# A change to a kernel

A Trainium2 kernel in Tile for eight cores. Each change is traced through the code before it is run; then its result is given, and at the end why.

## The inputs

From the reference program:

~~~python
D_MODEL = 1024
BATCH = 1
SEQ = 512
DEPTH = 2
HEAD_DIM = 64
N_HEADS_A = D_MODEL // (2 * HEAD_DIM)
N_HEADS_B = D_MODEL // (2 * HEAD_DIM)
N_KV_B = N_HEADS_B // 4
N_HEADS_C = D_MODEL // HEAD_DIM
WINDOW_B = 128
DILATION_PAIRS = ((128, 1), (512, 4), (2048, 16))
BLOCK = 128
D_FF = 4 * D_MODEL
EPS = 1e-6
EVEN_IN_WIDTH = 3 * N_HEADS_A * HEAD_DIM + N_HEADS_B * HEAD_DIM + 2 * N_KV_B * HEAD_DIM
EVEN_MIX_WIDTH = (N_HEADS_A + N_HEADS_B) * HEAD_DIM
ODD_IN_WIDTH = 3 * N_HEADS_C * HEAD_DIM + N_HEADS_C
ODD_MIX_WIDTH = N_HEADS_C * HEAD_DIM
kernel_name = "hybrid_dilated_swa_sink_fox_sqrelu"
_drawn_inputs = setup_float32
def setup_float32(seed: int = 0) -> dict:
    key = jax.random.key(0)
    ks = jax.random.split(key, 18)
    n_even = (DEPTH + 1) // 2
    n_odd = DEPTH // 2
    d = D_MODEL
    def nrm(k, shape, fan_in):
        return jax.random.normal(k, shape, jnp.float32) * fan_in ** -0.5
    def gain(k, shape):
        return 1.0 + 0.02 * jax.random.normal(k, shape, jnp.float32)
    return {
        "x": jax.random.normal(ks[0], (BATCH, SEQ, d), jnp.float32),
        "g_mix": gain(ks[1], (DEPTH, d)),
        "g_mlp": gain(ks[2], (DEPTH, d)),
        "w_in_even": nrm(ks[3], (n_even, d, EVEN_IN_WIDTH), d),
        "a_q_gain": gain(ks[4], (n_even, HEAD_DIM)),
        "a_k_gain": gain(ks[5], (n_even, HEAD_DIM)),
        "b_q_gain": gain(ks[6], (n_even, HEAD_DIM)),
        "b_k_gain": gain(ks[7], (n_even, HEAD_DIM)),
        "b_sinks": 0.5 * jax.random.normal(ks[8], (n_even, N_HEADS_B), jnp.float32),
        "w_out_even": nrm(ks[9], (n_even, EVEN_MIX_WIDTH, d), EVEN_MIX_WIDTH),
        "w_in_odd": nrm(ks[10], (n_odd, d, ODD_IN_WIDTH), d),
        "b_forget": jax.random.uniform(ks[11], (n_odd, N_HEADS_C), jnp.float32, 2.0, 6.0),
        "c_q_gain": gain(ks[12], (n_odd, HEAD_DIM)),
        "c_k_gain": gain(ks[13], (n_odd, HEAD_DIM)),
        "w_out_odd": nrm(ks[14], (n_odd, ODD_MIX_WIDTH, d), ODD_MIX_WIDTH),
        "w_up": nrm(ks[15], (DEPTH, d, D_FF), d),
        "w_down": nrm(ks[16], (DEPTH, D_FF, d), D_FF),
    }
def setup_float32(seed=0):
    import zlib
    import numpy as np
    out = dict(_drawn_inputs(seed))
    spreads = {}
    factors = {'g_mix': 4.632,
     'a_q_gain': 8.0,
     'a_k_gain': 8.0,
     'b_q_gain': 8.0,
     'b_k_gain': 8.0,
     'c_q_gain': 8.0,
     'c_k_gain': 8.0,
     'b_sinks': 64.0}
    for name, (base, spread) in spreads.items():
        noise = np.random.default_rng([zlib.crc32(name.encode()), seed]).standard_normal(out[name].shape)
        drawn = base * np.exp(spread * noise) if base else spread * noise
        out[name] = __import__('jax').numpy.asarray(drawn.astype(out[name].dtype))
    for name, factor in factors.items():
        out[name] = (out[name] * factor).astype(out[name].dtype)
    return out
def setup_inputs():
    return {k: jnp.asarray(v).astype(jnp.bfloat16) for k, v in setup_float32(0).items()}
~~~

## The kernel

This version passes the check below.

~~~python
import math
import numpy as np
import ml_dtypes
from concourse import bass, mybir
ALL = ("core_a", "core_b", "hbm")
F32 = mybir.dt.float32
BF = mybir.dt.bfloat16
FP = mybir.dt.float16
FR = mybir.dt.float32r
ALU = mybir.AluOpType
AF = mybir.ActivationFunctionType
EPS = 1e-6
NEG = -1.0e30
BIG = 3.0e38
def input_shard_spec():
    return {
        "g_mlp": (None, ALL),
        "w_out_even": (None, None, ALL),
        "w_out_odd": (None, None, ALL),
        "w_up": (None, None, ALL),
        "w_down": (None, ALL, None),
    }
def _tables():
    p = np.arange(128)[:, None]
    ta = np.full((8, 128, 512), NEG, np.float32)
    tb = np.full((8, 128, 256), NEG, np.float32)
    da = 384 + p - np.arange(512)[None, :]
    db = 128 + p - np.arange(256)[None, :]
    mult = np.zeros(da.shape)
    mult += (da >= 0) & (da <= 128)
    mult += (da >= 0) & (da % 4 == 0) & (da <= 512)
    mult += (da >= 0) & (da % 16 == 0) & (da <= 2048)
    ok = mult > 0
    okb = (db >= 0) & (db < 128)
    slopes = 2.0 ** (-8.0 * np.arange(1, 17) / 16)
    for c in range(8):
        ta[c][ok] = (np.log(np.maximum(mult, 1)) - slopes[8 + c] * da)[ok]
        tb[c][okb] = (-slopes[c] * db)[okb]
    return ta, tb
def _consts():
    c = np.zeros((128, 896), np.float32)
    c[:, 0:128] = np.eye(128)
    c[0:64, 128:192] = 1.0
    c[64:128, 192:256] = 1.0
    q, k = np.arange(128)[:, None], np.arange(128)[None, :]
    c[:, 256:384] = np.where(k > q, NEG, 0.0)
    c[:, 384:512] = np.where(q <= k, 1.0, 0.0)
    c[:, 512:896] = 1.0
    return c.astype(ml_dtypes.bfloat16)
def kernel(tc, ins, outs):
    nc = tc.nc
    out = outs[0]
    ta_np, tb_np = _tables()
    ta_d = nc.inline_tensor(ta_np, name="tab_a")
    tb_d = nc.inline_tensor(tb_np, name="tab_b")
    cst_d = nc.inline_tensor(_consts(), name="cst")
    G = [list(range(8))]
    with tc.sbuf_pool(name="sb", bufs=1) as sb, tc.psum_pool(name="ps", bufs=1) as ps:
        def T(shape, dt, name):
            return sb.tile(shape, dt, name=name)
        def W(shape, dt, tag, bufs):
            return sb.tile(shape, dt, name=tag, tag=tag, bufs=bufs)
        def mm():
            return ps.tile([128, 512], F32, name="mm", tag="mm", bufs=3)
        def sc():
            return ps.tile([128, 512], F32, name="sc", tag="sc", bufs=3)
        def tp(dt=BF):
            return ps.tile([128, 8, 128], dt, name="sc", tag="sc", bufs=3)
        def sm():
            return ps.tile([128, 512], F32, name="sm", tag="sm", bufs=2)
        x = ins["x"][0]
        xt = W([128, 4, 1024], BF, "big", 1)
        cst = T([128, 896], BF, "cst")
        rows = T([16, 128], BF, "rows")
        nc.sync.dma_start(out=rows[0:8, :], in_=ins["g_mix"][0].rearrange("(a b) -> a b", a=8))
        nc.scalar.dma_start(out=cst[:, 0:256], in_=cst_d[:, 0:256])
        for t in range(2):
            nc.scalar.dma_start(out=xt[:, t, :], in_=x[t * 128:(t + 1) * 128, :])
        nc.scalar.preload_act_table_set("natural_log_exp_and_others")
        pid = nc.sync.partition_id()
        ident = cst[:, 0:128]
        bdones = cst[:, 128:256]
        maskneg = cst[:, 256:384]
        trione = cst[:, 384:896]
        w0 = W([128, 8, 384], BF, "win", 1)
        we = ins["w_in_even"][0].rearrange("(kt p) n -> p kt n", p=128)
        kv = nc.s_assert_within(pid >> 2, 0, 1, skip_runtime_bounds_check_because="the core index is below 8")
        def load_w0(*sl):
            for lo, off in sl:
                nc.sync.dma_start(out=w0[:, :, lo:lo + 64], in_=we[:, :, bass.ds(off, 64)])
        rows2 = T([16, 128], BF, "rows2")
        sinkr = T([128, 1], BF, "sinkr")
        TA = T([128, 512], F32, "TA")
        TB = T([128, 256], F32, "TB")
        ta_src = ta_d[bass.ds(pid, 1)].rearrange("a p k -> (a p) k")
        load_w0((0, pid * 64), (64, pid * 64 + 1536))
        nc.sync.dma_start(out=rows2[2:3, :], in_=ins["g_mix"][1:2, bass.ds(pid * 128, 128)])
        load_w0((128, pid * 64 + 512), (192, kv * 64 + 2048))
        nc.sync.dma_start(out=sinkr[:], in_=ins["b_sinks"][:, bass.ds(pid, 1)].partition_broadcast(128).rearrange("p a b -> p (a b)"))
        load_w0((256, pid * 64 + 1024), (320, kv * 64 + 2176))
        nc.sync.dma_start(out=TA[:, 256:512], in_=ta_src[:, 256:512])
        nc.sync.dma_start(out=TB[:], in_=tb_d[bass.ds(pid, 1)].rearrange("a p k -> (a p) k"))
        for t in range(2, 4):
            nc.sync.dma_start(out=xt[:, t, :], in_=x[t * 128:(t + 1) * 128, :])
        nc.sync.dma_start(out=TA[:, 0:256], in_=ta_src[:, 0:256])
        nc.gpsimd.dma_start(out=rows2[0:2, :], in_=ins["g_mlp"][:, :])
        for r, (a, b) in enumerate((("a_q_gain", "b_q_gain"), ("a_k_gain", "b_k_gain"))):
            nc.gpsimd.dma_start(out=rows2[3 + r:4 + r, 0:64], in_=ins[a][:, :])
            nc.gpsimd.dma_start(out=rows2[3 + r:4 + r, 64:128], in_=ins[b][:, :])
        for r, a in enumerate(("c_q_gain", "c_k_gain")):
            nc.gpsimd.dma_start(out=rows2[5 + r:6 + r, :].rearrange("a (o n) -> a o n", o=2), in_=ins[a][:, :].rearrange("a (o n) -> a o n", o=1).to_broadcast([1, 2, 64]))
        xc = T([128, 4, 128], BF, "xc")
        nc.sync.dma_start(out=xc[:], in_=x[:, bass.ds(pid * 128, 128)].rearrange("(t p) d -> p t d", p=128))
        wo0 = T([128, 8, 128], BF, "wo0")
        woe = ins["w_out_even"][0]
        for i in range(2):
            nc.sync.dma_start(out=wo0[i * 64:(i + 1) * 64], in_=woe[i * 512:(i + 1) * 512, :].rearrange("(r p) n -> p r n", p=64))
        wu, wd = [], []
        def load_mlp(l):
            u = T([128, 8, 512], BF, "wu0") if l == 0 else W([128, 8, 512], BF, "big", 1)
            d = T([128, 4, 1024], BF, "wd0") if l == 0 else W([128, 4, 1024], BF, "big2", 1)
            wu.append(u)
            wd.append(d)
            us_, ds_ = ins["w_up"][l].rearrange("(kt p) n -> p kt n", p=128), ins["w_down"][l].rearrange("(kt p) n -> p kt n", p=128)
            nu, nd = (8, 1) if l == 0 else (2, 1)
            return [(u[:, i:i + nu, :], us_[:, i:i + nu, :]) for i in range(0, 8, nu)] + \
                [(d[:, i:i + nd, :], ds_[:, i:i + nd, :]) for i in range(0, 4, nd)]
        later = []
        def feed(ap):
            if later:
                dst, src = later.pop(0)
                nc.gpsimd.tensor_copy(dst[:, 0, 0:1], ap)
                nc.sync.dma_start(out=dst, in_=src)
        first = load_mlp(0)
        nc.sync.dma_start(out=first[0][0], in_=first[0][1])
        nc.sync.dma_start(out=cst[:, 256:896], in_=cst_d[:, 256:896])
        epsb = T([128, 1], F32, "epsb")
        nc.vector.memset(epsb[:], EPS)
        eps2b = T([128, 1], F32, "eps2b")
        nc.vector.memset(eps2b[:], EPS * EPS)
        eps8 = T([8, 128], BF, "eps8")
        nc.vector.memset(eps8[:], EPS * 64.0 / 1024.0)
        wz = T([128, 256], BF, "wz")
        nc.vector.memset(wz[:], 0.0)
        onesc = T([128, 1], BF, "onesc")
        nc.vector.memset(onesc[:], 1.0)
        ones8 = T([8, 128], F32, "ones8")
        nc.vector.memset(ones8[:], 1.0)
        NH, HT = 2, 256
        yall = [[T([128, 8, HT], FP, f"yall{l}{h}") for h in range(NH)] for l in range(2)]
        x1all = [[T([128, 8, HT], BF, f"x1all{l}{h}") for h in range(NH)] for l in range(2)]
        prt = [[T([128, 8, HT], BF, f"prt{l}{h}") for h in range(NH - l)] for l in range(2)]
        ss1 = [[T([8, HT], FR, f"ss1_{l}{h}") for h in range(NH)] for l in range(2)]
        x2all = [T([128, 8, HT], FP, f"x2all{h}") for h in range(NH)]
        ss2 = [T([8, HT], FR, f"ss2_{h}") for h in range(NH)]
        oall = T([128, 2, 8, 128], BF, "oall")
        prc = [T([128, 8, 128], BF, f"prc{c}") for c in range(2)]
        oac = [T([128, 8, 128], BF, f"oac{c}") for c in range(2)]
        shared = [t[:] for t in (*yall[0], *yall[1], *x1all[0], *x1all[1], *prt[0], *prt[1],
                                 *ss1[0], *ss1[1], *x2all, *ss2, oall, *prc, *oac)]
        with tc.collective(replica_groups=G, shared_outs=shared, sems=len(shared)) as cc:
            sems = iter(cc.sems)
            def bcast(dst, src, **kw):
                s = next(sems)
                inc = cc.remote_dma_broadcast_einops(dst[:], src[:], remote_sem=s, **kw)
                cc.wait_inc(s, inc, acquire=[dst[:]])
            wr = W([128, 8, 256], FR, "wr", 1)
            wv = [W([128, 4, 128], FR, "us", 2) for _ in range(2)]
            gc = T([128, 16], F32, "gc")
            gsm = T([128, 8], F32, "gsm")
            gq = T([128, 2], F32, "gq")
            nsink = T([128, 1], F32, "nsink")
            bdr = T([128, 128], FR, "bdr")
            ones8r = T([8, 128], FR, "ones8r")
            identf = T([128, 128], F32, "identf")
            ident16 = T([128, 128], FP, "ident16")
            xres = [T([128, HT], F32, f"xres{h}") for h in range(NH)]
            xg = [T([128, HT], F32, f"xg{h}") for h in range(NH)]
            def gains_first():
                gp = tp()
                nc.tensor.transpose(gp[:, 0, 0:8], rows[0:8, :], ident[0:8, 0:8])
                nc.vector.tensor_copy(gsm[:], gp[:, 0, 0:8])
            def fold():
                for m in range(2):
                    for kt in range(8):
                        dst = wr[:, kt, m * 128:m * 128 + 128]
                        src = w0[:, kt, m * 128:m * 128 + 128]
                        if kt == 6:
                            nc.gpsimd.tensor_scalar(dst, src, gsm[:, kt:kt + 1], None, ALU.mult)
                        elif kt == 5:
                            nc.scalar.activation(dst, src, AF.Copy, scale=gsm[:, kt:kt + 1])
                        else:
                            with tc.issue_after(marks["evd", 0, 1].ins):
                                nc.vector.tensor_scalar(dst, src, gsm[:, kt:kt + 1], None, ALU.mult)
            def fold_v(kts, eng):
                for kt in kts:
                    eng.tensor_scalar(wv[kt // 4][:, kt % 4, :], w0[:, kt, 256:384], gsm[:, kt:kt + 1], None, ALU.mult)
            def gains_rest():
                gp = tp()
                nc.tensor.transpose(gp[:, 0, 0:7], rows2[0:7, :], ident[0:7, 0:7])
                nc.vector.tensor_copy(gc[:, 8:15], gp[:, 0, 0:7])
                marks["gq"] = nc.vector.tensor_scalar(gq[:], gc[:, 11:15:2], 0.125, None, ALU.mult)
                nc.vector.tensor_scalar(nsink[:], sinkr[:], -1.0, None, ALU.mult)
            def residual(h):
                r = tp()
                for i in range(2):
                    nc.tensor.transpose(r[:, i, :], xc[:, 2 * h + i, :], ident)
                nc.vector.tensor_copy(xres[h][:], r[:, 0:2, :])
                nc.gpsimd.tensor_scalar(xg[h][:], xres[h][:], gc[:, 8:9], None, ALU.mult)
            qT = [T([128, 512], (FR, FP)[l], f"qT{l}") for l in range(2)]
            kT = [T([128, 512], (FR, FP)[l], f"kT{l}") for l in range(2)]
            V = [T([128, 4, 128], FP, f"V{l}") for l in range(2)]
            rst0 = [T([128, 2], F32, f"rst{h}") for h in range(NH)]
            e0 = [T([128, 2], BF, f"e0{h}") for h in range(NH)]
            lhi = T([128, 4, 2], BF, "lhi")
            llo = T([128, 4, 2], BF, "llo")
            xT0 = [W([128, 8, HT], FR, "big2", 1)] + [[W([128, 4, HT], FR, n, 1) for n in ("ncum", "xw")]]
            marks = {}
            held = []
            def prep_t(h):
                for i in range(2):
                    for g in range(2):
                        p = ps.tile([128, 8, 128], BF, name="mm", tag="mm", bufs=3) if h == 0 and i + g == 2 else tp()
                        for k in range(4):
                            nc.tensor.transpose(p[:, 4 * i + k, :], xt[:, 2 * h + i, (4 * g + k) * 128:(4 * g + k + 1) * 128], ident)
                        dst = xT0[0][:, 4 * g:4 * g + 4, :] if h == 0 else xT0[1][g][:]
                        dst = dst[:, :, i * 128:(i + 1) * 128]
                        src = p[:, 4 * i:4 * i + 4, :]
                        if g == 0:
                            if h == 1:
                                with tc.issue_after(marks["ps"].ins):
                                    nc.vector.tensor_copy(dst, src)
                            else:
                                marks["evd", h, i] = nc.vector.tensor_copy(dst, src)
                        else:
                            marks["ev", h] = nc.scalar.copy(dst, src)
                        yield
            def prep_s(h):
                ssx = T([128, 2], F32, f"ssx{h}")
                for i in range(2):
                    junk = W([128, 8, HT], BF, "snd", 2)[:, 0:4, :].rearrange("p a b -> p (a b)")
                    m = None if h == i == 0 else marks["ev", 0] if h == 0 else marks["act", 1, 1] if i == 0 else marks["pt"]
                    if m is None:
                        nc.scalar.activation(junk, xt[:, 2 * h + i, :], AF.Square, accum_out=ssx[:, i:i + 1])
                    else:
                        with tc.issue_after(m.ins):
                            nc.scalar.activation(junk, xt[:, 2 * h + i, :], AF.Square, accum_out=ssx[:, i:i + 1])
                    yield
                nc.vector.tensor_scalar(e0[h][:], ssx[:], EPS / 16.0, 64.0 * EPS * EPS, ALU.mult, ALU.add)
                nc.scalar.activation(rst0[h][:], ssx[:], AF.Ln, bias=epsb[:], scale=1.0 / 1024)
                nc.scalar.activation(rst0[h][:], rst0[h][:], AF.Exp, scale=-0.5)
            def qkv(l, h, xT, w):
                def xk(kt, ts=slice(0, HT)):
                    return xT[kt // 4][:, kt % 4, ts] if l == 0 and h == 1 else xT[:, kt, ts]
                def wvk(kt):
                    return wv[kt // 4][:, kt % 4, :] if l == 0 else w[0][:, kt, 256:256 + nv]
                nv = 128 if l == 0 else 130
                qk = [mm(), mm()]
                vv = mm()
                sq = W([128, 512], FR, "sq", 2)
                rs = W([128, 512], F32, "rs", 2)
                hs = slice(2 * h, 2 * h + 2)
                v3 = vv[:, 0:2 * nv].rearrange("p (i n) -> p i n", i=2)
                if l == 1:
                    sb8 = T([8, HT], BF, f"sb8{h}")
                    rv = T([128, 2], F32, f"rv{h}")
                def proj(m):
                    n = 0
                    for pi, wp in enumerate(w):
                        for kt in range(8):
                            nc.tensor.matmul(qk[m][:, 0:HT], wp[:, kt, m * 128:(m + 1) * 128], xk(kt),
                                             start=kt == 0 and pi == 0, stop=kt == 7 and pi == len(w) - 1)
                            n += 1
                            if n % (2 + 2 * l) == 0:
                                yield
                    marks["sq", l, h, m] = nc.scalar.activation(sq[:, m * HT:(m + 1) * HT], qk[m][:, 0:HT], AF.Square)
                def vals():
                    for i in range(2):
                        for kt in range(8):
                            nc.tensor.matmul(vv[:, i * nv:(i + 1) * nv], xk(kt, slice(i * 128, (i + 1) * 128)), wvk(kt), start=kt == 0, stop=kt == 7)
                        yield
                    if l == 0 and h == 0:
                        nc.vector.tensor_scalar(V[0][:, 0, :], v3[:, 0, :], rst0[0][:, 0:1], None, ALU.mult)
                        nc.scalar.activation(V[0][:, 1, :], v3[:, 1, :], AF.Copy, scale=rst0[0][:, 1:2])
                    elif l == 0:
                        for i in range(2):
                            nc.vector.tensor_scalar(V[0][:, 2 * h + i, :], v3[:, i, :], rst0[h][:, i:i + 1], None, ALU.mult)
                def norm(m):
                    ms = sm()
                    cs = slice(m * HT, (m + 1) * HT)
                    nc.tensor.matmul(ms[:, 0:HT], bdr[:], sq[:, cs], start=True, stop=False)
                    if l == 0:
                        for i in range(2):
                            nc.tensor.matmul(ms[:, i * 128:(i + 1) * 128], e0[h][:, i:i + 1].to_broadcast([128, 128]), ident, start=False, stop=i == 1)
                    else:
                        nc.tensor.matmul(ms[:, 0:HT], eps8[:], sb8[:], start=False, stop=True)
                    nc.scalar.activation(rs[:, cs], ms[:, 0:HT], AF.Ln, bias=eps2b[:] if l == 1 else 0.0, scale=1.0 / 64)
                    marks["act", 1 + h + 2 * l, m] = nc.scalar.activation(rs[:, cs], rs[:, cs], AF.Exp, scale=-0.5)
                    if m == 0:
                        marks["q", l, h] = nc.vector.scalar_tensor_tensor(qT[l][:, h * HT:(h + 1) * HT], qk[0][:, 0:HT], gq[:, l:l + 1], rs[:, 0:HT], ALU.mult, ALU.mult)
                    else:
                        marks["dve", 1 + 2 * (h + l)] = nc.vector.scalar_tensor_tensor(kT[l][:, h * HT:(h + 1) * HT], qk[1][:, 0:HT], gc[:, 12 + 2 * l:13 + 2 * l], rs[:, HT:512], ALU.mult, ALU.mult)
                def gate_rs():
                    rp = sm()
                    for i in range(2):
                        nc.tensor.matmul(rp[:, i:i + 1], ss2[h][:, i * 128:(i + 1) * 128], ones8r[:, 0:1], start=True, stop=True)
                    nc.scalar.activation(rv[:], rp[:, 0:2], AF.Ln, bias=epsb[:], scale=1.0 / 1024)
                    nc.scalar.activation(rv[:], rv[:], AF.Exp, scale=-0.5)
                def gate_vals():
                    z = T([128, 2, 2], F32, f"z{h}")
                    for i in range(2):
                        nc.vector.scalar_tensor_tensor(z[:, i, :], v3[:, i, 128:130], rv[:, i:i + 1], bfr[:], ALU.mult, ALU.add)
                    az = T([128, 2, 2], F32, f"az{h}")
                    nc.vector.scalar_tensor_tensor(az[:], z[:], -1.0, z[:], ALU.mult, ALU.min)
                    nc.scalar.activation(az[:], az[:], AF.Exp)
                    nc.scalar.activation(az[:], az[:], AF.Ln, bias=1.0)
                    lf = T([128, 2, 2], F32, f"lf{h}")
                    nc.vector.scalar_tensor_tensor(lhi[:, hs, :], z[:], 0.0, az[:], ALU.min, ALU.subtract)
                    nc.vector.scalar_tensor_tensor(lf[:], z[:], 0.0, az[:], ALU.min, ALU.subtract)
                    nc.vector.tensor_tensor(llo[:, hs, :], lf[:], lhi[:, hs, :], ALU.subtract)
                    for i in range(2):
                        nc.scalar.activation(V[1][:, 2 * h + i, :], v3[:, i, 0:128], AF.Copy, scale=rv[:, i:i + 1])
                def cumsum():
                    for hd in range(2):
                        cp = mm()
                        lo = h * HT
                        for j in range(2):
                            src = trione[:, 0:HT - j * 128]
                            for part in (lhi, llo):
                                nc.tensor.matmul(cp[:, j * 128:HT], part[:, 2 * h + j, hd:hd + 1].to_broadcast([128, 128]), src,
                                                 start=j == 0 and part is lhi, stop=j == 1 and part is llo)
                        if h == 0:
                            marks["ncum"] = nc.scalar.mul(ncum[:, hd, 0:HT], cp[:, 0:HT], -1.0)
                        else:
                            nc.scalar.activation(ncum[:, hd, lo:lo + HT], cp[:, 0:HT], AF.Identity, scale=-1.0, bias=ncum[:, hd, lo - 1:lo])
                        yield
                if l == 0:
                    yield from proj(0)
                    yield from proj(1)
                    norm(0)
                    vg = vals()
                    if h == 1:
                        next(vg)
                    norm(1)
                    yield
                    yield from vg
                else:
                    yield from proj(0)
                    pk = proj(1)
                    next(pk)
                    yield
                    if h == 1:
                        yield from pk
                    nc.gpsimd.tensor_copy(sb8[:], ss2[h][:])
                    norm(0)
                    yield
                    yield from pk
                    gate_rs()
                    vg = vals()
                    next(vg)
                    yield
                    norm(1)
                    yield from vg
                    gate_vals()
                    yield
                    yield from cumsum()
            ybf = [[T([128, HT], FP, f"ybf{l}{h}") for h in range(NH)] for l in range(2)]
            def softmax(l, t, hd, n, s, bias, sink):
                nm = f"{l}{t}{hd}"
                S = W([128, 520], F32, "S", 3)
                neg = T([128, 1], F32, "neg" + nm)
                P = W([128, 520], FP, "P", 4)
                den = T([128, 1], F32, "den" + nm)
                if sink:
                    nc.gpsimd.tensor_copy(S[:, n:n + 1], nsink[:])
                marks["ttr", nm] = nc.vector.tensor_tensor_reduce(S[:, 0:n], s[:, 0:n], bias, -1.0, nsink[:] if sink else BIG, ALU.add, ALU.min, neg[:])
                ne = n + (1 if sink else 0)
                marks["exp"] = nc.scalar.activation(P[:, 0:ne], S[:, 0:ne], AF.Exp, bias=neg[:], scale=-1.0, accum_out=den[:])
                nc.vector.reciprocal(den[:], den[:])
                marks["ps"] = nc.vector.tensor_scalar(P[:, 0:n], P[:, 0:n], den[:], None, ALU.mult)
                return P
            def attn(l, h):
                yp = sm()
                blocks, todo = [], []
                for i in range(2):
                    t = 2 * h + i
                    ts = slice(t * 128, (t + 1) * 128)
                    for hd in range(2):
                        j0 = max(t - 1, 0) if (l == 0 and hd == 1) else 0
                        n = (t + 1 - j0) * 128
                        ph = slice(hd * 64, hd * 64 + 64)
                        s = mm() if l == 1 and i + hd == 2 else sc()
                        nc.tensor.matmul(s[:, 0:n], qT[l][ph, ts], kT[l][ph, j0 * 128:(t + 1) * 128], start=True, stop=l == 0)
                        if l == 1:
                            nc.tensor.matmul(s[:, n - 128:n], ident, maskneg, start=False, stop=True)
                            bias = ncum[:, hd, 0:n]
                        elif hd == 0:
                            bias = TA[:, (3 - t) * 128:512]
                        else:
                            bias = TB[:, 256 - n:256]
                        todo.append((i, hd, j0, n // 128, (l, t, hd, n, s, bias, l == 0 and hd == 1)))
                        def soft():
                            i_, hd_, j_, n_, args = todo.pop(0)
                            blocks.append((i_, hd_, j_, n_, softmax(*args)))
                        if l == 0 or len(blocks) + len(todo) == 4:
                            while todo:
                                soft()
                        yield
                        if l == 1 and len(todo) == 3:
                            soft()
                prev = None
                def pv():
                    i, hd, j0, nb, PT = prev
                    ph = slice(hd * 64, hd * 64 + 64)
                    for b in range(nb):
                        nc.tensor.matmul(yp[ph, i * 128:(i + 1) * 128], V[l][:, j0 + b, ph], PT[:, b, :], start=b == 0, stop=b == nb - 1)
                for bi, (i, hd, j0, nb, P) in enumerate(blocks):
                    PT = W([128, 4, 128], FP, "PT", 4)
                    p = tp(FP)
                    for b in range(nb):
                        nc.tensor.transpose(p[:, b, :], P[:, b * 128:(b + 1) * 128], ident16[:])
                    if bi % 2 == 0:
                        nc.vector.tensor_copy(PT[:, 0:nb, :], p[:, 0:nb, :])
                    else:
                        marks["pt"] = nc.scalar.copy(PT[:, 0:nb, :], p[:, 0:nb, :])
                    yield
                    if prev is not None:
                        pv()
                    prev = (i, hd, j0, nb, PT)
                yield
                pv()
                nc.vector.tensor_copy(ybf[l][h][:], yp[:, 0:HT])
                bcast(yall[l][h], ybf[l][h], repeat="R p f -> S p R f")
                yield
            x1 = [[T([128, HT], F32, f"x1_0{h}")[:] for h in range(NH)]]
            r2 = [[T([128, HT], F32, "r2_00")[:]], []]
            def stats(src, dst, ny=2, after=None):
                s2 = W([128, HT], BF, "s2", 2)
                if after is None:
                    nc.scalar.activation(s2[:], src, AF.Square)
                else:
                    with tc.issue_after(after.ins):
                        nc.scalar.activation(s2[:], src, AF.Square)
                for _ in range(ny):
                    yield
                sp = sm()
                nc.tensor.matmul(sp[0:1, 0:HT], onesc[:], s2[:], start=True, stop=True)
                sr = W([1, HT], dst.dtype, "sr", 2)
                nc.scalar.copy(sr[:], sp[0:1, 0:HT])
                bcast(dst, sr, repeat="R p f -> S (R p) f")
                yield
            def regain(h):
                nc.gpsimd.tensor_scalar(xg[h][:], xres[h][:], gc[:, 9:10], None, ALU.mult)
            def outproj(l, h):
                op = mm() if h == 0 else sc()
                for r in range(8):
                    nc.tensor.matmul(op[:, 0:HT], wo[l][:, r, :], yall[l][h][:, r, :], start=r == 0, stop=r == 7)
                pay = T([128, HT], BF, f"pay{l}{h}")
                nc.vector.scalar_tensor_tensor(pay[:], op[:, 0:HT], gc[:, 8 + l:9 + l], xg[h][:], ALU.mult, ALU.add)
                bcast(x1all[l][h], pay, repeat="R p f -> S p R f")
                if h == 0:
                    yield
                nc.vector.tensor_tensor(x1[l][h], op[:, 0:HT], xres[h][:], ALU.add)
                yield from stats(x1[l][h], ss1[l][h], 4)
            def rstd2(l, h):
                sp = sm()
                nc.tensor.matmul(sp[:, 0:HT], ones8r[:], ss1[l][h][:], start=True, stop=True)
                nc.scalar.activation(r2[l][h], sp[:, 0:HT], AF.Ln, bias=epsb[:], scale=1.0 / 1024)
                nc.scalar.activation(r2[l][h], r2[l][h], AF.Exp, scale=-1.0)
            def mlp_up(l, h, us):
                for mp in range(2):
                    u = mm()
                    for m in range(2):
                        for kt in range(8):
                            mi = 2 * mp + m
                            nc.tensor.matmul(u[:, m * HT:(m + 1) * HT], wu[l][:, kt, mi * 128:(mi + 1) * 128], x1all[l][h][:, kt, :], start=kt == 0, stop=kt == 7)
                            if kt % 4 == 3:
                                yield
                    ur = W([128, 512], FP, "ur", 2)
                    nc.scalar.activation(ur[:], u[:], AF.Relu)
                    nc.vector.tensor_tensor(us[:, 2 * mp:2 * mp + 2, :].rearrange("p a b -> p (a b)"), ur[:], ur[:], ALU.mult)
                    feed(ur[:, 0:1])
            def mlp(l, h):
                us = W([128, 4, HT], BF, "us", 2)
                yield from mlp_up(l, h, us)
                snd = W([128, 8, HT], BF, "snd", 2)
                ds = [mm(), mm()]
                def down(d, mi, kts):
                    m = mi % 2
                    for kt in kts:
                        nc.tensor.matmul(d[:, m * HT:(m + 1) * HT], wd[l][:, kt, mi * 128:(mi + 1) * 128], us[:, kt, :], start=kt == 0 and (m == 0 or mi > 3), stop=kt == 3 and (m == 1 or mi > 3))
                for mp in range(2):
                    down(ds[mp], 2 * mp, (0, 1))
                    down(ds[mp], 2 * mp + 1, (0, 1))
                    yield
                for mp in range(4):
                    if mp == 2:
                        rstd2(l, h)
                    if mp < 2:
                        d = ds[mp]
                        down(d, 2 * mp, (2, 3))
                        down(d, 2 * mp + 1, (2, 3))
                        yield
                    else:
                        d = mm()
                        for m in range(2):
                            down(d, 2 * mp + m, range(4))
                            yield
                    dst = snd[:, 2 * mp:2 * mp + 2, :].rearrange("p a b -> p (a b)")
                    if mp % 2 == 0:
                        nc.vector.tensor_copy(dst, d[:])
                    else:
                        nc.scalar.copy(dst, d[:])
                    if mp < 3:
                        feed(dst[:, 0:1])
                bcast(prt[l][h], snd, rearrange="R p S f -> S p R f")
            def mlp_last():
                us = W([128, 4, HT], BF, "us", 2)
                yield from mlp_up(1, 1, us)
                for c in range(2):
                    snd = W([128, 8, HT], BF, "snd", 2)
                    def down(d, q, kts):
                        for kt in kts:
                            nc.tensor.matmul(d[:], us[:, kt, c * 128:(c + 1) * 128], wd[1][:, kt, q * 512:(q + 1) * 512], start=kt == 0, stop=kt == 3)
                    ds = [mm(), mm()] if c == 0 else []
                    for q, d in enumerate(ds):
                        down(d, q, (0, 1))
                        yield
                    for q in range(2):
                        d = ds[q] if c == 0 else mm()
                        if c == 1:
                            down(d, q, (0, 1))
                            yield
                        down(d, q, (2, 3))
                        yield
                        dst = snd[:, 2 * q:2 * q + 2, :].rearrange("p a b -> p (a b)")
                        nc.vector.tensor_copy(dst[:, 0:256], d[:, 0:256])
                        nc.scalar.copy(dst[:, 256:512], d[:, 256:512])
                    bcast(prc[c], snd[:, 0:4, :].rearrange("p a (b f) -> p (a b) f", f=128), rearrange="R p S f -> S p R f")
            rlast = T([128, 2], F32, "rlast")
            def rstd_last():
                sp = sm()
                for c in range(2):
                    nc.tensor.matmul(sp[:, c:c + 1], ss1[1][1][:, c * 128:(c + 1) * 128], ones8r[:, 0:1], start=True, stop=True)
                nc.scalar.activation(rlast[:], sp[:, 0:2], AF.Ln, bias=epsb[:], scale=1.0 / 1024)
                nc.scalar.activation(rlast[:], rlast[:], AF.Exp, scale=-1.0)
            def turn():
                p = sc()
                for c in range(2):
                    nc.tensor.transpose(p[:, c * 128:(c + 1) * 128], x1[1][1][:, c * 128:(c + 1) * 128], identf[:])
                nc.scalar.copy(x1t[:].rearrange("p a b -> p (a b)"), p[:, 0:HT])
            def fin_last(c):
                sp = sm()
                for r in range(8):
                    nc.tensor.matmul(sp[:, 0:128], ident, prc[c][:, r, :], start=r == 0, stop=r == 7)
                ob = T([128, 128], BF, f"obc{c}")
                nc.vector.scalar_tensor_tensor(ob[:], sp[:, 0:128], rlast[:, c:c + 1], x1t[:, c, :], ALU.mult, ALU.add)
                bcast(oac[c], ob, repeat="R p f -> S p R f")
                nc.sync.dma_start(out=out[0, HT + c * 128:HT + (c + 1) * 128, :], in_=oac[c][:].rearrange("p r f -> p (r f)"))
            def fin(l, h):
                if l == 0:
                    x1g = W([128, HT], F32, "x1g", 1)
                    nc.scalar.activation(x1g[:], x1[0][h], AF.Copy, scale=gc[:, 10:11])
                    r2g = W([128, HT], F32, "r2g", 1)
                    nc.scalar.activation(r2g[:], r2[0][h], AF.Copy, scale=gc[:, 10:11])
                sp = sm()
                for r in range(8):
                    nc.tensor.matmul(sp[:, 0:HT], ident, prt[l][h][:, r, :], start=r == 0, stop=r == 7)
                tmp = W([128, HT], F32, "tmp", 2)
                if l == 0:
                    nc.vector.tensor_tensor(tmp[:], sp[:, 0:HT], r2g[:], ALU.mult)
                    pay = T([128, HT], FP, f"pay2{h}")
                    nc.vector.tensor_tensor(pay[:], tmp[:], x1g[:], ALU.add)
                    bcast(x2all[h], pay, repeat="R p f -> S p R f")
                    if h == 1:
                        yield
                    tmp2 = W([128, HT], F32, "tmp", 2)
                    if h == 1:
                        with tc.issue_after(marks["ttr", "101"].ins):
                            nc.vector.tensor_tensor(tmp2[:], sp[:, 0:HT], r2[0][h], ALU.mult)
                    else:
                        nc.vector.tensor_tensor(tmp2[:], sp[:, 0:HT], r2[0][h], ALU.mult)
                    nc.vector.tensor_tensor(xres[h][:], tmp2[:], x1[0][h], ALU.add)
                    yield from stats(xres[h][:], ss2[h], 4 - 3 * h, marks.get("ncum"))
                    return
                nc.vector.tensor_tensor(tmp[:], sp[:, 0:HT], r2[l][h], ALU.mult)
                ob = T([128, HT], BF, f"ob{h}")
                nc.vector.tensor_tensor(ob[:], tmp[:], x1[1][h], ALU.add)
                yield
                yield
                p = tp()
                for i in range(2):
                    nc.tensor.transpose(p[:, i, :], ob[:, i * 128:(i + 1) * 128], ident)
                ot = T([128, 2, 128], BF, f"ot{h}")
                nc.vector.tensor_copy(ot[:], p[:, 0:2, :])
                bcast(oall, ot, repeat="R p t f -> S p t R f")
                nc.sync.dma_start(out=out[0, h * HT:(h + 1) * HT, :].rearrange("(t p) d -> p t d", p=128),
                                  in_=oall[:].rearrange("p t r f -> p t (r f)"))
            w1 = W([128, 8, 386], BF, "win", 1)
            wodd = ins["w_in_odd"][0].rearrange("(kt p) n -> p kt n", p=128)
            bfr = T([128, 2], BF, "bfr")
            wo1 = T([128, 8, 128], BF, "wo1")
            wo = [wo0, wo1]
            def run(g, n=10 ** 6):
                for _ in range(n):
                    if next(g, True):
                        return
            def weave(main, bg, n=1):
                for _ in main:
                    run(bg, n)
            def chain(*gs):
                for g in gs:
                    yield from g
            def each(f, *a):
                f(*a)
                yield
            def warm(n, pool=sm):
                p = pool()
                for _ in range(n):
                    nc.tensor.matmul(p[:, 0:256], wz[:, 0:128], wz[:], start=True, stop=True)
            with tc.manual_schedule(engines={mybir.EngineType.PE}):
                warm(8)
                gains_first()
                warm(4)
                run(prep_t(0))
                run(prep_s(0))
                warm(7)
                nc.vector.tensor_copy(bdr[:], bdones)
                nc.vector.tensor_copy(ones8r[:], ones8[:])
                nc.vector.tensor_copy(identf[:], ident)
                nc.vector.tensor_copy(ident16[:], ident)
                fold()
                for s in range(3):
                    nc.sync.dma_start(out=w1[:, :, s * 128:(s + 1) * 128], in_=wodd[:, :, bass.ds(pid * 128 + s * 1024, 128)])
                nc.sync.dma_start(out=w1[:, :, 384:386], in_=wodd[:, :, bass.ds(pid * 2 + 3072, 2)])
                last = nc.sync.dma_start(out=bfr[:], in_=ins["b_forget"][:, bass.ds(pid * 2, 2)].partition_broadcast(128).rearrange("p a b -> p (a b)"))
                g = qkv(0, 0, xT0[0], [wr])
                run(g, 8)
                gains_rest()
                fold_v((5, 6, 7), nc.gpsimd)
                with tc.issue_after(marks["gq"].ins):
                    fold_v(range(5), nc.vector)
                run(g, 1)
                warm(8)
                ss = prep_s(1)
                run(ss, 1)
                a0 = attn(0, 0)
                run(a0, 4)
                run(g)
                run(prep_t(1))
                for _ in range(4):
                    warm(2, mm)
                    run(a0, 1)
                warm(1, mm)
                run(a0)
                run(ss)
                bg = qkv(0, 1, xT0[1], [wr])
                run(bg, 9)
                residual(0)
                for dst, src in first[1:]:
                    nc.gpsimd.tensor_copy(dst[:, 0, 0:1], ybf[0][0][:, 0:1])
                    nc.sync.dma_start(out=dst, in_=src)
                woo = ins["w_out_odd"][0].rearrange("(kt p) n -> p kt n", p=128)
                later.extend([(wo1[:, i:i + 4, :], woo[:, i:i + 4, :]) for i in (0, 4)] + load_mlp(1))
                o0 = outproj(0, 0)
                run(o0, 1)
                run(bg)
                ncum = W([128, 2, 512], F32, "ncum", 1)
                xw = W([128, 4, HT], F32, "xw", 1)
                x1.append([xw[:, 0, :], xw[:, 1, :]])
                r2[0].append(xw[:, 2, :])
                r2[1].append(xw[:, 3, :])
                a1 = attn(0, 1)
                run(a1, 2)
                run(o0, 1)
                run(a1, 2)
                warm(10, mm)
                m0 = mlp(0, 0)
                run(a1, 1)
                run(m0, 1)
                run(a1, 1)
                run(m0, 1)
                run(a1, 1)
                run(m0, 1)
                run(a1, 1)
                run(m0, 1)
                run(a1, 1)
                run(m0, 1)
                run(a1)
                run(m0, 1)
                run(o0)
                residual(1)
                run(m0, 3)
                weave(outproj(0, 1), m0)
                run(m0)
                m1 = mlp(0, 1)
                run(m1, 8)
                weave(fin(0, 0), m1)
                run(m1)
                g = qkv(1, 0, x2all[0], [w1])
                run(g, 8)
                regain(0)
                f = fin(0, 1)
                run(f, 1)
                a0 = attn(1, 0)
                run(a0, 3)
                run(g)
                run(a0, 1)
                run(f, 1)
                warm(6, mm)
                bg = qkv(1, 1, x2all[1], [w1])
                run(a0, 1)
                run(bg, 1)
                run(a0, 1)
                run(bg, 1)
                run(a0, 1)
                run(f)
                run(bg, 1)
                run(a0, 1)
                run(a0, 1)
                run(bg, 1)
                run(a0)
                run(bg, 2)
                o0 = outproj(1, 0)
                run(bg, 1)
                run(o0, 1)
                run(bg, 1)
                regain(1)
                a1 = attn(1, 1)
                run(a1, 2)
                run(bg)
                run(a1, 1)
                run(o0, 1)
                run(a1, 1)
                warm(4, mm)
                m0 = mlp(1, 0)
                run(m0, 3)
                run(a1, 2)
                run(m0, 1)
                run(a1, 2)
                run(m0, 1)
                run(a1)
                run(m0, 1)
                run(o0)
                run(m0, 3)
                weave(outproj(1, 1), m0)
                run(m0)
                m1 = mlp_last()
                run(m1, 8)
                f = fin(1, 0)
                run(f, 1)
                run(m1, 2)
                run(f)
                x1t = W([128, 2, 128], F32, "wr", 1)
                rstd_last()
                turn()
                run(m1)
                fin_last(0)
                warm(12)
                fin_last(1)
~~~

## The check

Each version is built for the chip and then run in the instruction-level simulator with its race detector on. The run must end, and the outputs must be finite and agree with the reference within bounds. A version can fail by a data race, a semaphore race, a deadlock, NaN or inf, wrong values, a read of memory that it has not written, or a refusal by the build. The simulator fills memory that was never written with NaN and refuses most reads of bytes that still belong to an earlier tile. Tile gives a tile its slot at its first write; tiles of one tag take their slots in the order in which the code first writes them, while other ready work may be reordered; a deadlock over slots is found when the kernel is built. The race detector takes semaphore waits and drains, with what follows from them, as order. Queue order serves between TensorE's matmuls and transposes, except in the row-tile case below; on another engine it does not order a compute instruction's write after an earlier compute instruction's read, whatever the distance. It also counts as data races, when nothing orders them, two engines on one PSUM bank and 32-partition quadrant, reads included; two matmuls from different row tiles of one tiling mode into one bank and quadrant; and two Pool instructions in which different Q7 cores both read or both write the same 16 partitions, the cores being counted from each operand's start partition. A wait on an engine's compute instruction covers its earlier compute instructions. Most reads of SBUF or PSUM bytes last written under another tensor's name are refused, padding included.

## Change 1, to the kernel above

~~~diff
--- before.py
+++ after.py
@@ -187,7 +187,7 @@
                         src = w0[:, kt, m * 128:m * 128 + 128]
                         if kt == 6:
                             nc.gpsimd.tensor_scalar(dst, src, gsm[:, kt:kt + 1], None, ALU.mult)
-                        elif kt == 5:
+                        elif kt == 5 or kt == 4 and m == 1:
                             nc.scalar.activation(dst, src, AF.Copy, scale=gsm[:, kt:kt + 1])
                         else:
                             with tc.issue_after(marks["evd", 0, 1].ins):
@@ -220,18 +220,17 @@
             def prep_t(h):
                 for i in range(2):
                     for g in range(2):
-                        p = ps.tile([128, 8, 128], BF, name="mm", tag="mm", bufs=3) if h == 0 and i + g == 2 else tp()
+                        p = ps.tile([128, 8, 128], BF, name="mm", tag="mm", bufs=3) if h == 1 or i + g == 2 else tp()
                         for k in range(4):
                             nc.tensor.transpose(p[:, 4 * i + k, :], xt[:, 2 * h + i, (4 * g + k) * 128:(4 * g + k + 1) * 128], ident)
                         dst = xT0[0][:, 4 * g:4 * g + 4, :] if h == 0 else xT0[1][g][:]
                         dst = dst[:, :, i * 128:(i + 1) * 128]
                         src = p[:, 4 * i:4 * i + 4, :]
-                        if g == 0:
-                            if h == 1:
-                                with tc.issue_after(marks["ps"].ins):
-                                    nc.vector.tensor_copy(dst, src)
-                            else:
-                                marks["evd", h, i] = nc.vector.tensor_copy(dst, src)
+                        if h == 1:
+                            with tc.issue_after(marks["pt", (g + 1) % 2].ins):
+                                (nc.scalar.copy if g else nc.vector.tensor_copy)(dst, src)
+                        elif g == 0:
+                            marks["evd", h, i] = nc.vector.tensor_copy(dst, src)
                         else:
                             marks["ev", h] = nc.scalar.copy(dst, src)
                         yield
@@ -239,7 +238,7 @@
                 ssx = T([128, 2], F32, f"ssx{h}")
                 for i in range(2):
                     junk = W([128, 8, HT], BF, "snd", 2)[:, 0:4, :].rearrange("p a b -> p (a b)")
-                    m = None if h == i == 0 else marks["ev", 0] if h == 0 else marks["act", 1, 1] if i == 0 else marks["pt"]
+                    m = None if h == i == 0 else marks["ev", 0] if h == 0 else marks["act", 1, 1] if i == 0 else marks["pt", 0]
                     if m is None:
                         nc.scalar.activation(junk, xt[:, 2 * h + i, :], AF.Square, accum_out=ssx[:, i:i + 1])
                     else:
@@ -340,6 +339,7 @@
                     norm(0)
                     vg = vals()
                     if h == 1:
+                        yield
                         next(vg)
                     norm(1)
                     yield
@@ -389,7 +389,7 @@
                         j0 = max(t - 1, 0) if (l == 0 and hd == 1) else 0
                         n = (t + 1 - j0) * 128
                         ph = slice(hd * 64, hd * 64 + 64)
-                        s = mm() if l == 1 and i + hd == 2 else sc()
+                        s = mm() if i + hd == 2 and (l == 1 or h == 0) else sc()
                         nc.tensor.matmul(s[:, 0:n], qT[l][ph, ts], kT[l][ph, j0 * 128:(t + 1) * 128], start=True, stop=l == 0)
                         if l == 1:
                             nc.tensor.matmul(s[:, n - 128:n], ident, maskneg, start=False, stop=True)
@@ -420,9 +420,9 @@
                     for b in range(nb):
                         nc.tensor.transpose(p[:, b, :], P[:, b * 128:(b + 1) * 128], ident16[:])
                     if bi % 2 == 0:
-                        nc.vector.tensor_copy(PT[:, 0:nb, :], p[:, 0:nb, :])
+                        marks["pt", 1] = nc.vector.tensor_copy(PT[:, 0:nb, :], p[:, 0:nb, :])
                     else:
-                        marks["pt"] = nc.scalar.copy(PT[:, 0:nb, :], p[:, 0:nb, :])
+                        marks["pt", 0] = nc.scalar.copy(PT[:, 0:nb, :], p[:, 0:nb, :])
                     yield
                     if prev is not None:
                         pv()
@@ -635,28 +635,25 @@
                 nc.sync.dma_start(out=w1[:, :, 384:386], in_=wodd[:, :, bass.ds(pid * 2 + 3072, 2)])
                 last = nc.sync.dma_start(out=bfr[:], in_=ins["b_forget"][:, bass.ds(pid * 2, 2)].partition_broadcast(128).rearrange("p a b -> p (a b)"))
                 g = qkv(0, 0, xT0[0], [wr])
-                run(g, 8)
+                run(g, 9)
                 gains_rest()
                 fold_v((5, 6, 7), nc.gpsimd)
-                with tc.issue_after(marks["gq"].ins):
-                    fold_v(range(5), nc.vector)
-                run(g, 1)
+                fold_v(range(5), nc.vector)
                 warm(8)
                 ss = prep_s(1)
                 run(ss, 1)
                 a0 = attn(0, 0)
                 run(a0, 4)
                 run(g)
-                run(prep_t(1))
-                for _ in range(4):
-                    warm(2, mm)
-                    run(a0, 1)
-                warm(1, mm)
+                run(a0, 4)
+                pt = prep_t(1)
+                run(pt, 2)
                 run(a0)
+                residual(0)
+                run(pt, 2)
                 run(ss)
                 bg = qkv(0, 1, xT0[1], [wr])
                 run(bg, 9)
-                residual(0)
                 for dst, src in first[1:]:
                     nc.gpsimd.tensor_copy(dst[:, 0, 0:1], ybf[0][0][:, 0:1])
                     nc.sync.dma_start(out=dst, in_=src)
~~~

### Trace

1. The diff, in order.
   - `fold`: the tile kt 4, m 1 of `wr` moves from Vector to ScalarE.
   - `prep_t`: all four half-1 staging tiles take tag "mm". Their evacuations are queued behind `marks["pt", 1]` (Vector, g 0) or `marks["pt", 0]` (ScalarE, g 1).
   - `prep_s`: it reads the key `("pt", 0)`.
   - `qkv`: one more `yield` for l 0, h 1, after `norm(0)`.
   - `attn`: the score tile with i+hd 2 goes to tag "mm" for l 0, h 0 as well; the marks become `("pt", 1)` and `("pt", 0)`.
   - Driver: `run(g, 8)` becomes `run(g, 9)` before `gains_rest()`. The later `run(g, 1)` and the `issue_after(marks["gq"].ins)` go. `prep_t(1)` is moved and split, its warm matmuls go, and `residual(0)` moves up.

2. The `fold` hunk: for kt 4, m 1, `nc.scalar.activation(dst, src, AF.Copy, scale=gsm[:, kt:kt + 1])` reads `w0` (bf16, SBUF) and `gsm`, and writes FR in SBUF. This is the same form as kt 5. `gsm` is written whole by `nc.vector.tensor_copy(gsm[:], gp[:, 0, 0:8])` in `gains_first`, which precedes `fold`. The operand is legal and written; this closes.

3. The `marks` keys: is `("pt", 0)` or `("pt", 1)` read before it exists? `attn(0, 0)` yields four times in the block loop and then once after each of four transposed blocks. `run(a0, 4)` followed by `run(a0, 4)` evacuates bi 0 to 3. bi 0 and 2 set `("pt", 1)` on Vector; bi 1 and 3 set `("pt", 0)` on ScalarE. `prep_t(1)` starts after that. g 0 selects `(0 + 1) % 2` = 1 with a Vector copy, and g 1 selects 0 with a ScalarE copy, so engines and marks match. The second half of `prep_s(1)` runs in `run(ss)`, later still. No key is missing.

4. Tag "mm", 3 slots: does the extra score tile stop the build? The writes go in the order `qk[0]`, `qk[1]`, the score tile of block (1, 1), then `vv` inside `vals`, since `run(a0, 4)` precedes `run(g)`. `vv` needs the slot of `qk[0]`, whose last reader is the `qT` instruction of `norm(0)`, traced before. The four `prep_t(1)` tiles then follow, each freed by its own copy; the two after `run(a0)` reuse slots whose readers are all traced. No cycle in the slots appears here.

5. The `qkv` count for g = `qkv(0, 0, ...)`. `w` is `[wr]`, so `proj` makes 8 matmuls and yields when `n % (2 + 2 * l) == 0`, that is at n 2, 4, 6 and 8. `proj(0)` gives yields 1 to 4, `proj(1)` yields 5 to 8. After yield 8 the code resumes into the second `marks["sq", ...]`, then `norm(0)`, `vg = vals()`, the `if h == 1` block (skipped, h is 0), `norm(1)`, and yield 9. `run` calls `next(g, True)`; a bare yield returns None, so it does not return early, and n is the exact number of steps.

6. Before the change, 8 steps stop at the end of `proj(1)`. `gains_rest()` follows, and `run(g, 1)` then emits both norms. After the change, `run(g, 9)` emits both norms, and `gains_rest()` comes after them. The new yield for h 1 does not alter this count.

7. What do the norms read? `norm(0)` ends in `nc.vector.scalar_tensor_tensor(qT[l][:, h * HT:(h + 1) * HT], qk[0][:, 0:HT], gq[:, l:l + 1], rs[:, 0:HT], ALU.mult, ALU.mult)`, reading `gq[:, 0:1]`. `norm(1)` reads `gc[:, 12 + 2 * l:13 + 2 * l]`, that is `gc[:, 12:13]`.

8. Is there an earlier writer of either? `gq` and `gc` are tiles made by `T`. `gc` is written only by `nc.vector.tensor_copy(gc[:, 8:15], gp[:, 0, 0:7])` in `gains_rest`, and `gq` only by the `marks["gq"]` instruction there. `gains_first` writes only `gsm`. `gains_rest` is called once, now after step 9 of g. So both reads are traced before any write of those bytes.

9. Could the scheduler put the writes in front? The dependencies come from the traced access history: the read comes first and the write second, so the recorded relation makes the write follow the read. No line creates the reverse edge, and manual scheduling covers PE only. The other inputs of the norms (`e0[0]`, `bdr`, `sq`) are written earlier, in `prep_s(0)`, the `bdr` copy and `proj`. The gain operands are the ones without data.

10. Remaining places. For h 1, `run(bg, 9)` now stops after `norm(0)`, and the later `run(bg)` runs `norm(1)` before `attn(0, 1)` is begun: closed. `residual(0)` reads `gc[:, 8:9]` and `xc` after `gains_rest`: closed. `fold_v` for kt 0 to 4 loses only an issue order; `vals` reads `wv` in `run(g)`, later: closed.

11. Weighing: the reads of `gq[:, 0:1]` and `gc[:, 12:13]` before their only writers are certain on every schedule and are met early, in half 0 of layer 0. A tile takes its slot at its first write, so these reads have no written bytes behind them. The forecast is a refused read of never-written memory. A stop in the build over the unplaced tile, or NaN carried into `qT`, are less likely names for the same fault.

Verdict before the run: it reads memory that it has not written, or goes out of bounds (chance of passing: 3 in 100).

### Result

The version read memory that it had not written, or went out of bounds.

~~~text
concourse.bass_interp.WorkerFailure: Worker process crashed during simulation: 1 (exit code 1), 2 (exit code 1), 3 (exit code 1), 4 (exit code 1), 5 (exit code 1), 6 (exit code 1), 7 (exit code 1), 8 (exit code 1)
Worker 1 raised RuntimeError: Attempt to read data for sbuf tensor gq_188 (id: 53) accessed memory that's uninitialized
(The other workers' errors are in this exception's `raised`, and on stderr.)
~~~

## Trying a fix

Steps 6 to 8 found it. The message's `gq_188` on worker 1 is the `gq` tile that `norm(0)` reads while `run(g, 9)` precedes `gains_rest()`. The repair must put each gain write before the instruction of the norms that reads it; splitting the run at 8 also cures `gc[:, 12:13]`.

~~~diff
--- before.py
+++ after.py
@@ -636,6 +636,7 @@
                 last = nc.sync.dma_start(out=bfr[:], in_=ins["b_forget"][:, bass.ds(pid * 2, 2)].partition_broadcast(128).rearrange("p a b -> p (a b)"))
                 g = qkv(0, 0, xT0[0], [wr])
-                run(g, 9)
+                run(g, 8)
                 gains_rest()
+                run(g, 1)
                 fold_v((5, 6, 7), nc.gpsimd)
                 fold_v(range(5), nc.vector)
~~~

Both projections end at step 8, then `gc` and `gq` are written, and step 9 emits the norms that read them. The value folds stay behind the norms, and all other hunks stay. The count of 9 steps is unchanged. The risk is a second fault in the new order of tag "mm", where `op` now precedes the second `vv`; its slots all have traced last readers when needed, so passing is likely. Chance of passing: 90 in 100.

The patched version was refused by the build.

~~~text
(Matmult: I-958)Source Kernel "test_kernel:timed_kernel"File "kernel.py",line 305 [INTERNAL_ERROR] [NCC_IXCG864] ISA check failed - Please open a support ticket at https:/issues/new. You may also be able to obtain more information using the 'XLA_IR_DEBUG' and 'XLA_HLO_DEBUG' environment variables.
~~~

### A second try, on top of the first

The run names no gain tile: the new message is a build refusal, so it does not contradict the first cause. NCC_IXCG864 says that the ISA check failed for `Matmult` I-958 at line 305, giving no field. By the diff's numbering, line 305 is the `rp` matmul of `gate_rs`: float32r operands, one moving column, and for i 1 an output four bytes past an 8-byte boundary. The kernel before the change holds the same form and passes, so what set it off is not shown; the single-column float32r form is only the likely ground. A repair on that likely ground can give that matmul an even column count and an 8-byte-aligned output without altering its sums. `rstd_last` has the same form and is mended too.

~~~diff
--- before.py
+++ after.py
@@ -303,6 +303,6 @@
                     rp = sm()
                     for i in range(2):
-                        nc.tensor.matmul(rp[:, i:i + 1], ss2[h][:, i * 128:(i + 1) * 128], ones8r[:, 0:1], start=True, stop=True)
-                    nc.scalar.activation(rv[:], rp[:, 0:2], AF.Ln, bias=epsb[:], scale=1.0 / 1024)
+                        nc.tensor.matmul(rp[:, 2 * i:2 * i + 2], ss2[h][:, i * 128:(i + 1) * 128], ones8r[:, 0:2], start=True, stop=True)
+                    nc.scalar.activation(rv[:], rp[:, 0:4:2], AF.Ln, bias=epsb[:], scale=1.0 / 1024)
                     nc.scalar.activation(rv[:], rv[:], AF.Exp, scale=-0.5)
                 def gate_vals():
@@ -542,6 +542,6 @@
                 sp = sm()
                 for c in range(2):
-                    nc.tensor.matmul(sp[:, c:c + 1], ss1[1][1][:, c * 128:(c + 1) * 128], ones8r[:, 0:1], start=True, stop=True)
-                nc.scalar.activation(rlast[:], sp[:, 0:2], AF.Ln, bias=epsb[:], scale=1.0 / 1024)
+                    nc.tensor.matmul(sp[:, 2 * c:2 * c + 2], ss1[1][1][:, c * 128:(c + 1) * 128], ones8r[:, 0:2], start=True, stop=True)
+                nc.scalar.activation(rlast[:], sp[:, 0:4:2], AF.Ln, bias=epsb[:], scale=1.0 / 1024)
                 nc.scalar.activation(rlast[:], rlast[:], AF.Exp, scale=-1.0)
             def turn():
~~~

Each sum is now written twice into an aligned pair of columns, and ScalarE reads columns 0 and 2, so the values stay the same. The tiles are 512 columns wide, so no space is added. If the refusal comes from the single-column float32r form, both places close. The heavy doubt is that the earlier kernel builds with that form, so the refusal may have another ground and return. Chance of passing: 40 in 100.

The patched version passed the check.

The pass confirms both patches together. Gains now precede both norms, which cures the unwritten reads, though not run on a chip. It gives up only tracing `gains_rest()` after the norms; the value folds stay behind them. The two-column form was a guess at the refused field: the build accepts it, but why the kernel before the change built with one column stays unshown. The `rstd_last` hunk was not tested alone.

## Why change 1 failed

By the stated check, a version can fail by a read of memory that it has not written, and the simulator refused this read of `gq`. Tile keeps the traced order between a read and a later write of the same bytes, so it does not move that write ahead of the read. Before the change, these lines were protected by running `gains_rest()` after eight steps and `run(g, 1)` after it.

The second refusal came from the build, by an ISA check on a `Matmult`. It went away when the float32r matmuls of `gate_rs` and `rstd_last` took two columns and an 8-byte-aligned output. The runs give no general rule against one column, since the kernel before the change has that form and passes.

The code settles the chip for the first fault (not run): queries would be scaled by whatever bytes lay in that slot, not by the gain, so the result on a chip would be wrong.

The trace in hindsight. Steps 5 to 8 decided it, and they hold.

The first result settles the doubt left in step 11: the simulator refused the read before any NaN was reported. That `gq` is named rather than `gc` fits `norm(0)` preceding `norm(1)`. The second unwritten read, `gc[:, 12:13]`, is not named in the message; the patched version lacks it too, because both norms run after `gains_rest()`.

That the simulation began bears out steps 3 and 4, since a missing key or a deadlock over slots would have stopped the kernel from being built. The pass agrees with the closures of steps 2 and 10. The trace did not foresee the build's refusal of a `Matmult`, and nothing printed ties it to a hunk of the change.

To carry over. When a generator's step count is changed around a call that writes its operands, count the yields by hand and list which instructions now come before the call. Then find the first writer of every operand they read.
